# Two-layer attention trunk with latent, forgetting and memory heads

A Trainium2 kernel in Tile, and a series of changes to it. Each change is traced through the code, then its result is given.

The kernel projects normalised tokens in `proj_a` and `proj_b`, stores split or raw operands in DRAM tiles of the `scratch` pool, and then runs attention heads and a gated output projection for each of two layers. Most SBUF space is a set of single-buffer tiles, one per entry of `SLOTS`; a `Box` takes such a tile and hands out views of it. PSUM is one tile named `banks`, and `Banks` and `BankRing` hand out views of its eight banks. Value scales come from `vmax_add`, which keeps a running absolute maximum, and `vmax_scale`, which turns it into a power of two and its inverse. Dependencies are recorded from each access as the code is traced, so the traced order of writes and reads decides what waits for what.

## The inputs

The reference program's inputs, by name, type and shape:

~~~text
x: float32 [1, 2048, 1024]
mem: float32 [1, 256, 1024]
positions: int32 [1, 2048]
norm_pre: float32 [2, 1024]
norm_post: float32 [2, 1024]
mem_norm: float32 [1024]
w_mem_kv: float32 [2, 1024, 512]
w_out: float32 [2, 1024, 1024]
w_in_a: float32 [1, 1024, 1952]
q_norm_a: float32 [1, 384]
kv_norm_a: float32 [1, 256]
w_q_up_a: float32 [1, 384, 1152]
w_kv_up_a: float32 [1, 256, 1536]
w_in_b: float32 [1, 1024, 3596]
b_f: float32 [1, 12]
~~~

## The kernel

This version passes the check below. Parts that the changes do not touch are left out, as marked.

~~~python
import math
from contextlib import ExitStack
import numpy as np
import concourse.bass as bass
import concourse.tile as tile
from concourse import mybir
from concourse._compat import with_exitstack
F32 = mybir.dt.float32
F32R = mybir.dt.float32r
F16 = mybir.dt.float16
BF16 = mybir.dt.bfloat16
I32 = mybir.dt.int32
AF = mybir.ActivationFunctionType
ALU = mybir.AluOpType
AX = mybir.AxisListType
PSUM = bass.MemoryType.PSUM
DRAM = bass.MemoryType.DRAM
P = 128
D = 1024
S = 2048
NT = S // P
KC = D // P
WC = 264
VW = 260
G = 512
NG = S // G
HEADS = 12
DH = 64
NOPE = 64
ROPE = 32
HR = ROPE // 2
QK = NOPE + ROPE
QL = 384
KVL = 256
NMEM = 256
MEMW = 256
MEMH = 4
VC = 2 * DH + 1
NR = 4
FB = NR + 2 * NG
EPS = 1e-6
THETA = 10000.0
LEAD = {0: 5.0, 1: 5.0}
BATCH = 2
AHEAD = 5
MORE_Q = 6
PV_AHEAD = 120
MEM_EARLY = {0: 6, 1: 8}
MEM_FIRST = {0: 4, 1: 4}
MEM_AFTER = {0: (2, 3), 1: (1, 3)}
POOL_SHARE = {"mla": 0.45, "fox": 0.75, "mem": 0.5}
RUNUP = 1.7
ROW_AFTER = 1024
NMS = AHEAD + 2
VALUES_AFTER = 3 * 1024
LOGP = 8.0 * math.log(2.0)
NEG = -1.0e30
SLOTS = {**{f"A{k}": 16384 for k in range(9)}, **{f"R{k}": 8448 for k in range(5)}, "S": 8192, "G": 3168, "Q": 4224}
A_CQ, A_CKV, A_KR, A_QM, A_GATE = 0, 384, 640, 672, 928
B_Q, B_K, B_V, B_F, B_QM, B_GATE = 0, 768, 1536, 2304, 2316, 2572
# ... lines 61 to 71 left out
class Box:
    def __init__(self, pool, *slots, r=False, bufs=1):
        self.bufs, self.tags = bufs, {}
        self.free = [[pool.tile([P, SLOTS[x] // 4], F32R if r else F32, name="b" + x, tag=x, bufs=1), 0] for x in slots]
    def tile(self, shape, dtype, name=None, tag=None, bufs=None):
        tag = tag or name
        if tag not in self.tags:
            n = -(-words(shape, dtype) // 8) * 8
            at = []
            for _ in range(bufs or self.bufs):
                f = next((f for f in self.free if f[0].shape[1] - f[1] >= n), None)
                assert f is not None, (name, 4 * n, [4 * (f[0].shape[1] - f[1]) for f in self.free])
                at.append((f[0], f[1]))
                f[1] += n
            self.tags[tag] = [at, 0]
        t = self.tags[tag]
        t[1] += 1
        mem, at = t[0][(t[1] - 1) % len(t[0])]
        return view(mem, at, shape, dtype, name)
class Ring:
# ... lines 92 to 94 left out
    def pair(self):
        k = self.k % 2
        self.k += 1
        if k == len(self.w):
            self.w.append(tuple(self.K.box(x, r=True).tile([P, KC, WC], F32R, name=n)
                                for x, n in zip(self.slots[k], ("cwh", "cwl"))))
        return self.w[k]
class Stage:
    def __init__(self, K):
        self.K, self.b = K, {}
    def tile(self, shape, dtype, name, tag=None, bufs=None):
        s = "S" if dtype == F32R else "G"
        if s not in self.b:
            self.b[s] = self.K.box(s, r=s == "S", bufs=2 if s == "S" else 3)
        return self.b[s].tile(shape, dtype, name="pst" if s == "S" else "gst")
class Turn:
    def __init__(self, *tiles):
        self.tiles, self.k = list(tiles), 0
    def next(self):
        self.k += 1
        return self.tiles[(self.k - 1) % len(self.tiles)]
# ... lines 116 to 121 left out
    def __init__(self, place):
        self.place, self.t = place, None
# ... lines 124 to 130 left out
    def tile(self, shape, dtype, name=None, tag=None):
        self.k += 1
        return view(self.mem, self.banks[(self.k - 1) % len(self.banks)] * G, shape, dtype, name)
class BankRing:
    def __init__(self, mem, first, n):
        self.mem, self.first, self.n, self.at = mem, first, n, 0
    def tile(self, shape, dtype, name=None, tag=None):
        k = -(-words(shape, dtype) // G)
        if self.at + k > self.n:
            self.at = 0
        b = self.first + self.at
        self.at = (self.at + k) % self.n
        return view(self.mem, b * G, shape, dtype, name)
class Trunk:
    def __init__(self, tc, ins, out):
        self.tc, self.nc, self.i, self.out = tc, tc.nc, ins, out
        self.alt = 0
        self.owed = 0.0
    def hi(self, eng, out, in_, scale=1.0):
        nc = self.nc
        if eng == "act":
# ... lines 152 to 159 left out
    def pool_part(self, share, w):
# ... lines 161 to 163 left out
        return n
    def lo(self, eng, out, in_, hi, scale=1.0):
        nc = self.nc
        e = nc.vector if eng == "dve" else nc.gpsimd
        if hi.dtype == F32R:
            hi = hi.bitcast(F32)
        if isinstance(scale, float) and scale == 1.0:
            e.tensor_tensor(out=out, in0=in_, in1=hi, op=ALU.subtract)
        else:
            e.scalar_tensor_tensor(out=out, in0=in_, scalar=scale, in1=hi, op0=ALU.mult, op1=ALU.subtract)
    def evac(self, out, in_):
        self.alt ^= 1
        if self.alt:
            self.nc.scalar.activation(out, in_, AF.Copy)
        else:
            self.nc.vector.tensor_copy(out, in_)
    def rstd(self, pool, ssq, n, width, bufs=None, out=None):
        nc = self.nc
        v = pool.tile([P, width], F32, name="rs_v", tag="rs_v", bufs=bufs)
        s = pool.tile([P, width], F32, name="rs_s", tag="rs_s", bufs=bufs)
        r = pool.tile([P, width], F32, name="rs_r", tag="rs_r", bufs=bufs)
        t = pool.tile([P, width], F32, name="rs_t", tag="rs_t", bufs=bufs)
        o = pool.tile([P, width], F32, name="rs_o", tag="rs_o", bufs=bufs) if out is None else out
# ... lines 187 to 199 left out
    def constants(self, ctx):
        tc, nc = self.tc, self.nc
        cp = self.cp = ctx.enter_context(tc.tile_pool(name="consts", bufs=1))
        self.pool = ctx.enter_context(tc.tile_pool(name="slots", bufs=1))
        self.psum = ctx.enter_context(tc.tile_pool(name="banks", bufs=1, space=PSUM)).tile([P, 8 * G], F32, name="banks")
        self.sm = ctx.enter_context(tc.tile_pool(name="small", bufs=3))
        idf = cp.tile([P, P], F32, name="idf")
        nc.gpsimd.memset(idf, 0.0)
        nc.gpsimd.affine_select(out=idf, in_=idf, compare_op=ALU.not_equal, fill=1.0, base=0,
                                pattern=[[-1, P]], channel_multiplier=1)
        idr = cp.tile([P, P], F32R, name="idr")
        nc.vector.tensor_copy(idr, idf)
        idb = cp.tile([P, P], BF16, name="idb")
        nc.vector.tensor_copy(idb, idf)
        mkq = cp.tile([P, P], BF16, name="mkq")
        nc.gpsimd.memset(mkq, 0.0)
        nc.gpsimd.affine_select(out=mkq, in_=mkq, compare_op=ALU.is_ge, fill=NEG, base=0,
                                pattern=[[1, P]], channel_multiplier=-1)
        self.mqk = cp.tile([P, P], BF16, name="mqk")
        nc.gpsimd.memset(self.mqk, 0.0)
        nc.gpsimd.affine_select(out=self.mqk, in_=self.mqk, compare_op=ALU.is_ge, fill=NEG, base=0,
                                pattern=[[-1, P]], channel_multiplier=1)
        self.nmw = cp.tile([P, P + 4 * NMS], F32R, name="nmw")
        self.spread = cp.tile([P, NR], F32, name="spread")
        nc.gpsimd.memset(self.spread, 1.0)
        for base in (DH, QK):
            b = slice(base, base + 32)
            for sign in (1, -1):
                nc.gpsimd.affine_select(out=self.spread[b], in_=self.spread[b], compare_op=ALU.is_ge, fill=0.0, base=0,
                                        pattern=[[-sign, NR]], channel_multiplier=sign)
        ones = cp.tile([P, P], F32, name="ones")
        nc.gpsimd.memset(ones, 1.0)
        self.vmax = [cp.tile([P, 1], F32, name=f"vmax{l}") for l in range(4)]
        self.vscale = [cp.tile([P, 2], F32, name=f"vsc{l}") for l in range(4)]
# ... lines 234 to 238 left out
        nc.scalar.activation(cp.tile([P, 1], F32, name="one"), ones[:, 0:1], AF.Sqrt)
        self.idf, self.idr, self.idb, self.mkq, self.ones = idf, idr, idb, mkq, ones
        dp = ctx.enter_context(tc.tile_pool(name="scratch", bufs=1, space=DRAM))
        self.cs = dp.tile([P, 5, 2, S], F32, name="cs")
        self.qs = [dp.tile([P, 2, S], F32, name=f"qs{c}") for c in range(6)]
        self.ks = [dp.tile([P, 2, S], F32, name=f"ks{c}") for c in range(6)]
        self.qrs = dp.tile([HEADS, 2, HR, 2, S], F32, name="qrs")
        self.krs = dp.tile([ROPE, 2, S], F32, name="krs")
        self.qbs = [dp.tile([P, 2, S], F32, name=f"qbs{c}") for c in range(6)]
        self.kbs = [dp.tile([P, 2, S], F32, name=f"kbs{c}") for c in range(6)]
        self.fr = dp.tile([HEADS, FB, S], F32R, name="frd")
        self.vs = [dp.tile([S, HEADS * DH], F32, name=f"vs{l}") for l in range(2)]
        self.vsp = dp.tile([HEADS, P, NT, VC + 1], F16, name="vsp")
        self.qms = [[dp.tile([P, 2, S], F32, name=f"qms{l}_{c}") for c in range(2)] for l in range(2)]
        self.gs = [dp.tile([S, D], F32, name=f"gs{l}") for l in range(2)]
        self.kms = [dp.tile([DH, 2, MEMH, NMEM], F32, name=f"kms{l}") for l in range(2)]
        self.vms = [dp.tile([NMEM, MEMW], F32, name=f"vms{l}") for l in range(2)]
        self.ys = [dp.tile([S, D], F32, name=f"ys{l}") for l in range(2)]
        self.ws = dp.tile([KC, 2, P, D], F32, name="ws")
        self.h1 = [dp.tile([P, D], F32, name=f"h1_{t}") for t in range(NT)]
        self.cos, self.sin = (cp.tile([P, NT, HR], F32, name=x) for x in ("cos", "sin"))
        self.gq = cp.tile([P, 5], F32, name="gq")
        self.ssq = cp.tile([P, 2, NT], F32, name="ssq")
        self.rtok = cp.tile([P, 2, NT], F32, name="rtok")
    def box(self, *slots, r=False, bufs=1):
        return Box(self.pool, *slots, r=r, bufs=bufs)
    def banks(self, *b):
        return Banks(self.psum, *b)
    def hn_tiles(self, a, b):
        return tuple(self.box(x, r=True).tile([P, KC, G], F32R, name="h" + n) for x, n in ((a, "h"), (b, "l")))
    def bcast_row(self, tile_, row_ap):
        self.nc.sync.dma_start(out=tile_, in_=row_ap.partition_broadcast(tile_.shape[0]))
    def norm_t(self, x, out, junk, sp, pp, gain, hi_out, lo_out, rb=None):
        nc = self.nc
        ssq = sp.tile([P, 1], F32, name="nssq", tag="nssq")
# ... lines 274 to 280 left out
        for half in range(2):
            hs = slice(half * 4, half * 4 + 4)
            pt = pp.tile([P, 4, P], F32, name="npt", tag="npt")
# ... lines 284 to 288 left out
    def prologue(self, pt, npt, src, gain, hn, g, HN, xs=None):
        nc = self.nc
        for t in range(4 * g, 4 * g + 4):
            if xs:
                x = xs[t % 4]
            else:
                x = pt.tile([P, D], F32, name="nx", bufs=3)
# ... lines 296 to 301 left out
    def vmax_add(self, l, t):
        nc = self.nc
        m = self.cp.tile([P, 1], F32, name="vmx", tag="vmx", bufs=4)
        nc.vector.tensor_reduce(out=m, in_=t, axis=AX.X, op=ALU.max, apply_absolute_value=True)
        nc.vector.tensor_tensor(out=self.vmax[l], in0=self.vmax[l], in1=m, op=ALU.max)
    def vmax_scale(self, l, psum, tag):
        nc, pool = self.nc, self.cp
        ps = psum.tile([P, P], F32, name="vmt", tag=tag)
        nc.tensor.transpose(ps[0:1, :], self.vmax[l], self.idf)
        m = pool.tile([1, 1], F32, name="vm1", tag="vm1", bufs=1)
        nc.vector.tensor_reduce(out=m, in_=ps[0:1, :], axis=AX.X, op=ALU.max)
        pb = psum.tile([P, P], F32, name="vmb", tag=tag)
        nc.tensor.matmul(pb[:, 0:1], lhsT=self.ones[0:1, :], rhs=m, start=True, stop=True)
        e = pool.tile([P, 1], F32, name="vme", tag="vme", bufs=1)
        nc.vector.tensor_scalar(e, pb[:, 0:1], 1.0e-30, None, op0=ALU.max)
        nc.vector.tensor_scalar(e.bitcast(I32), e.bitcast(I32), 0x7F800000, None, op0=ALU.bitwise_and)
        sc = self.vscale[l]
        nc.vector.reciprocal(sc[:, 0:1], e)
        nc.vector.tensor_scalar(sc[:, 0:1], sc[:, 0:1], 2.0 ** 14, None, op0=ALU.mult)
        nc.vector.tensor_scalar(sc[:, 1:2], e, 2.0 ** -14, None, op0=ALU.mult)
    def rope_tables(self, tp, pp):
        nc, i = self.nc, self.i
        inv = tp.tile([P, HR], F32, name="rinv")
# ... lines 325 to 335 left out
        pi32 = tp.tile([NT, P], I32, name="rpi")
        nc.sync.dma_start(out=pi32, in_=i["positions"][0].rearrange("(t p) -> t p", p=P))
        pf = tp.tile([NT, P], F32, name="rpf")
        nc.vector.tensor_copy(pf, pi32)
        ps = pp.tile([P, NT], F32, name="rps", tag="pp")
        nc.tensor.transpose(ps, pf, self.idf[0:NT, 0:NT])
        pos = tp.tile([P, NT], F32, name="rpos")
        nc.vector.tensor_copy(pos, ps)
        ang = tp.tile([P, NT, HR], F32, name="rang")
        nc.vector.tensor_tensor(out=ang, in0=pos[:, :, None].to_broadcast([P, NT, HR]),
                                in1=inv[:, None, :].to_broadcast([P, NT, HR]), op=ALU.mult)
        for which, dst in (("cos", self.cos), ("sin", self.sin)):
            n = tp.tile([P, NT, HR], F32, name="rn", bufs=1)
            r = tp.tile([P, NT, HR], F32, name="rr", bufs=1)
# ... lines 350 to 360 left out
    def rope_k(self, tp, pp, stp, g):
# ... lines 362 to 364 left out
        a, b = (tp.tile([P, 4, HR], F32, name="kr" + x, bufs=2) for x in "ab")
        o = tp.tile([P, 4, ROPE], F32, name="kro")
# ... lines 367 to 370 left out
        ps = pp.tile([P, G], F32, name="krp")
# ... lines 372 to 374 left out
    def load_raw(self, ring, src, cols):
        raw = []
        for half in range(2):
            w = ring.raw.tile([P, KC // 2, WC], F32, name="cw")
# ... lines 379 to 393 left out
    def mm_t(self, pp, w, off, m, hn, ns=slice(0, G), ps=None):
        wh, wl = w
        hh, hl = hn
        if ps is None:
            ps = pp.tile([P, G], F32, name="pps", tag="pp")
# ... lines 399 to 402 left out
    def sink_split(self, stp, ps, m, dst, n=G, scale=1.0):
        st = stp.tile([P, 2, G], F32R, name="pst", tag="pst", bufs=2)
# ... lines 405 to 408 left out
    def mm_tok(self, pp, w, n, hn, o):
        wh, wl = w
        hh, hl = hn
        ps = pp.tile([P, G], F32, name="vps", tag="pp")
# ... lines 413 to 415 left out
    def gate_chunk(self, env, l, c, w, g):
# ... lines 417 to 419 left out
        for j in range(4):
            t = 4 * g + j
            ps = self.mm_tok(pp, w, 2 * P + kw, hn[g], slice(j * P, (j + 1) * P))
            st = stp.tile([P, WC], F32, name="gst", tag="gst", bufs=3)
# ... lines 424 to 440 left out
    def chunks_in_turn(self, ring, jobs, split):
        raw = {}
        W = {}
# ... lines 444 to 446 left out
        def prep(k):
            if k < len(jobs):
                W[k] = self.split_chunk(ring, raw.pop(k), *split)
                load(k + 1)
        return load, prep, W
    def proj_a(self):
# ... lines 453 to 462 left out
        def latent(c):
            s_id, members = (0, (0, 1, 2)) if c < 3 else (1, (3, 4))
            def sink(stp, ps, m, g):
                self.sink_split(stp, ps, m, self.cs[:, c, :, g * G:(g + 1) * G], scale=self.gq[:, c:c + 1])
                sq = sqp.tile([P, G], F32, name="sq")
# ... lines 468 to 473 left out
                pq = npt.tile([P, 4], F32, name="pssq")
# ... lines 475 to 479 left out
        def cols(*c):
            return (w, c)
        A, B = cols((0, 2 * P)), cols((2 * P, 3 * P), (A_QM, A_QM + P))
# ... lines 483 to 501 left out
        def pgain():
            if not gain:
                gain.append(pt.tile([P, D], F32, name="pgain", bufs=1))
# ... lines 505 to 507 left out
        xs = [first.tile([P, D], F32, name=f"nx{t}") for t in range(4)]
# ... lines 509 to 519 left out
        for g in range(NG):
            if g + 1 < NG:
                self.prologue(pt, npt, src, pgain, hn, g + 1, HN)
            else:
                load(0)
                self.rope_tables(self.box("A8"), pp)
            self.run_chunk(env, am, wa, g, 1 + (g == 0))
            if g == NG - 1:
                prep(0)
            self.run_chunk(env, bm, wb, g)
        for k, (_, run) in enumerate(jobs[:-2]):
            prep(k + 1)
            if k == 1:
                kt = self.box("Q")
                self.krt = kt.tile([P, NT, ROPE], F32, name="krt")
# ... lines 535 to 537 left out
            if k == 0:
                box["mem"] = self.mem_norm(npt)
        prep(len(jobs) - 1)
        up = self.up_start(pp)
        for g in (1, 2, 3, 0):
            for c in (2, 3):
                self.gate_chunk(env, 0, c, W[len(jobs) - 4 + c], g)
            self.rope_k(kt, pp, stp, g)
            up[g]()
    def mem_norm(self, npt):
        nc, i = self.nc, self.i
        mp, xp, gp = self.box("A8", r=True), self.box("Q"), self.box("G")
        mh = mp.tile([P, KC, NMEM], F32R, name="mh")
        ml = mp.tile([P, KC, NMEM], F32R, name="ml")
        for t in range(NMEM // P):
            x = xp.tile([P, D], F32, name="mx_")
            nc.sync.dma_start(out=x, in_=i["mem"][0, t * P:(t + 1) * P, :])
            def part(n):
                gn = gp.tile([P, G], F32, name="mgain")
                self.bcast_row(gn, i["mem_norm"][n:n + G])
                return gn
            gain = [lambda n=n: part(n) for n in range(0, D, G)]
            o = slice(t * P, (t + 1) * P)
            self.norm_t(x, x, ml[:, :, o], self.sm, npt, gain, mh[:, :, o], ml[:, :, o])
        return mh, ml
    def mem_k(self, env, l, wt, mem):
# ... lines 564 to 568 left out
    def mem_v(self, env, l, wt, mem, npt):
        stp, pp, _ = env
        for t in range(NMEM // P):
            o = slice(t * P, (t + 1) * P)
            ps = self.mm_tok(pp, wt, MEMW, mem, o)
            st = stp.tile([P, WC], F32, name="mvst", tag="gst", bufs=3)
# ... lines 575 to 577 left out
        self.vmax_scale(2 + l, npt, "npt")
    def up_start(self, pp):
        nc, i = self.nc, self.i
        B = {}
        def box(name, r=False):
            if name not in B:
                B[name] = self.box(name, r=r)
            return B[name]
        def part(name, c):
            n = 384 if name == "qr" else 768
            slot = dict(kn="A1", kv="A2", qn=("A3", "A3", "A4"), qr=("A3", "A5", "A7"))[name]
            b = box(slot if isinstance(slot, str) else slot[c], True)
            return tuple(b.tile([P, n], F32R, name=f"w{name}{x}{c}") for x in "hl")
        W = dict(kn=[], kv=[], qn=[], qr=[])
        cq = ((("A5", 2), ("A4", 2), ("A5", 1)), (("R1", 2), ("R2", 2), ("R3", 1)), (("A8", 2), ("A8", 2), ("Q", 1)))
        self.up = dict(W=W, cur={}, box=box)
        def c_load(g):
            out = {}
            for (slot, n), a in zip(cq[g % 3], (3, 0, 2)):
                ct = box(slot, True).tile([P, n, 2, G], F32R, name=f"uct{a}")
# ... lines 598 to 601 left out
        def tables(g, pp):
# ... lines 603 to 605 left out
            for nm, j in (("rk", 1), ("rq", 0), ("c", None), ("s", None)):
                if j is None:
                    t = box("A0").tile([P, 4, 8, HR], F32, name="ux")
                    tab = (self.cos if nm == "c" else self.sin)[:, ts]
                    nc.gpsimd.tensor_tensor(out=t, in0=tab[:, :, None, :].to_broadcast([P, 4, 8, HR]), in1=rq, op=ALU.mult)
                ps = pp.tile([P, G], F32, name="upt")
# ... lines 612 to 615 left out
                o = box(("R4", "R0")[g % 2]).tile([P, G], F32, name="ut" + nm)
# ... lines 617 to 629 left out
        def w_kv():
            for c in range(2):
                w = box("A0").tile([P, HEADS * (NOPE + DH)], F32, name="uw", bufs=2).rearrange("p (h d) -> p h d", h=HEADS)
# ... lines 633 to 638 left out
        def w_q(c):
            w = box("A0").tile([P, HEADS * (NOPE + DH)], F32, name="uw")[:, 0:HEADS * QK].rearrange("p (h d) -> p h d", h=HEADS)
# ... lines 641 to 651 left out
    def up_a(self):
# ... lines 653 to 656 left out
        raw = [box("A0").tile([P, HEADS * (NOPE + DH)], F32, name="uw")[:, 0:2 * G] for _ in range(2)]
        own = [s2p.tile([P, 2, G], F32R, name=f"us{k}") for k in range(3)]
        s2s = Turn(*own, *(x.bitcast(F32R).rearrange("p (a n) -> p a n", a=2) for x in raw))
        for g in range(NG):
# ... lines 661 to 668 left out
            def up_mm(nm, m, lo_c):
                ps = pp.tile([P, G], F32, name="upp", tag="upp")
# ... lines 671 to 684 left out
            for t in range(4):
                tsl = slice(t * P, (t + 1) * P)
                rt = self.rtok[:, 1, 4 * g + t:4 * g + t + 1]
                st = vp.tile([P, HEADS * DH], F32, name="usv", tag="usv")
                for n in range(2):
                    ns = slice(n * 384, (n + 1) * 384)
                    ps = pv.tile([P, 384], F32, name="upv", tag="upv")
# ... lines 692 to 702 left out
            for m in range(6):
                ps = up_mm("kn", m, 3)
                st = stp.tile([P, G], F32, name="ust", tag="ust")
# ... lines 706 to 709 left out
            for m in range(6):
                ps = up_mm("qn", m, 0)
                st = stp.tile([P, G], F32, name="ust", tag="ust")
                nc.vector.tensor_tensor(out=st, in0=ps, in1=rq, op=ALU.mult)
                up_split("dve" if m % 3 else "pool", st, (slice(0, P), self.qs[m][:, :, sl]))
                if m == 1:
                    x1, x2 = up_mm("qr", 0, 0), up_mm("qr", 1, 0)
                    for k, (u, v, op) in enumerate(((x1, x2, ALU.subtract), (x2, x1, ALU.add))):
                        t1 = stp.tile([P, G], F32, name="ut1", tag="ut1", bufs=2)
                        t2 = stp.tile([P, G], F32, name="ut2", tag="ut2", bufs=2)
# ... lines 720 to 723 left out
                elif m == 3:
                    x = up_mm("qr", 2, 0)
                    lo_, hi_ = slice(0, 64), slice(64, P)
                    t1 = stp.tile([P, G], F32, name="ut1", tag="ut1", bufs=2)
                    t2 = stp.tile([P, G], F32, name="ut2", tag="ut2", bufs=2)
# ... lines 729 to 734 left out
    def proj_b(self, hn0):
# ... lines 736 to 743 left out
        fl = sq.tile([P, NT, HEADS], F32, name="flog")
# ... lines 745 to 747 left out
        def value(ch):
            def run(wt):
                for t in range(NT):
                    ps = self.mm_tok(pp, wt, VW, hn[t // 4], slice((t % 4) * P, (t % 4) * P + P))
                    nv = min(VW, HEADS * DH - ch * VW)
                    st = stp.tile([P, WC], F32, name="vst", tag="gst", bufs=3)
                    self.evac(st[:, 0:nv], ps[:, 0:nv])
                    self.vmax_add(1, st[:, 0:nv])
                    nc.scalar.dma_start(out=self.vs[1][t * P:(t + 1) * P, ch * VW:ch * VW + nv], in_=st[:, 0:nv])
                    if nv < VW:
                        nc.vector.tensor_copy(fl[:, t, :], ps[:, nv:VW])
# ... lines 759 to 772 left out
        wb = self.split_chunk(ring, self.load_raw(ring, *B))
        for g in range(NG):
            if g + 1 < NG:
                self.prologue(self.xbox, npt, lambda t: self.h1[t], self.gpre, hn, g + 1, HN)
            else:
                load(0)
            self.run_chunk(env, am, wa, g)
            if g == NG - 1:
                prep(0)
            self.run_chunk(env, bm, wb, g)
        for k, (_, run) in enumerate(jobs[:-2]):
            prep(k + 1)
            run(W[k])
            if k == 2:
                self.vmax_scale(1, npt, "npt")
                self.forget(sq, self.box("A6"), npt, fl)
                vbox = self.box("A6")
            if 2 < k < 6:
                for c in (2 * k - 6, 2 * k - 5):
                    self.vsplit(vbox, c)
            if k == 5:
                wbox = self.box("A6", bufs=2)
            if k > 5:
                for c in (2 * k - 12, 2 * k - 11):
# ... lines 797 to 806 left out
    def vsplit(self, box, c):
        nc = self.nc
        n = NT // 2
        for a in (0, n):
            v = box.tile([P, n, 2 * DH], F32, name="vsr", bufs=2)
            nc.sync.dma_start(out=v, in_=self.vs[1][a * P:(a + n) * P, 2 * c * DH:2 * (c + 1) * DH].rearrange("(t p) d -> p t d", p=P))
            for j in range(2):
                st = box.tile([P, n, VC + 1], F16, name="vss", bufs=3)
                x, sc = v[:, :, j * DH:(j + 1) * DH], self.vscale[1][:, 0:1]
                nc.gpsimd.memset(st[:, :, 2 * DH:VC + 1], 1.0)
                self.hi("pool", st[:, :, DH:2 * DH], x, scale=sc)
                self.lo("dve", st[:, :, 0:DH], x, st[:, :, DH:2 * DH], scale=sc)
                nc.scalar.dma_start(out=self.vsp[2 * c + j, :, a:a + n], in_=st)
    def presplit(self, box, c):
        if c >= KC:
            return
        w = box.tile([P, D], F32, name="wsr")
        h, lo = (box.tile([P, D], F32R, name="ws" + x, bufs=1) for x in "hl")
        self.nc.sync.dma_start(out=w, in_=self.i["w_out"][1, c * P:(c + 1) * P, :])
        self.hi("pool", h, w)
        self.lo("dve", lo, w, h)
        for k, x in enumerate((h, lo)):
            self.nc.scalar.dma_start(out=self.ws[c, k], in_=x.bitcast(F32))
    def forget(self, tp, tb, fpp, fl):
        nc, i = self.nc, self.i
        bf = tp.tile([P, HEADS], F32, name="fbf")
        self.bcast_row(bf, i["b_f"][0])
        z = tp.tile([P, NT, HEADS], F32, name="fz")
        nc.vector.tensor_tensor(out=z, in0=fl, in1=bf[:, None, :].to_broadcast([P, NT, HEADS]), op=ALU.add)
        a = tp.tile([P, NT, HEADS], F32, name="fa")
        nc.vector.tensor_scalar(a, z, -1.0, None, op0=ALU.mult)
        nc.vector.tensor_tensor(out=a, in0=a, in1=z, op=ALU.min)
        nc.scalar.activation(a, a, AF.Exp)
        nc.scalar.activation(a, a, AF.Ln, bias=1.0)
        nc.vector.tensor_scalar(z, z, 0.0, None, op0=ALU.min)
        lf = z
        nc.vector.tensor_tensor(out=lf, in0=z, in1=a, op=ALU.subtract)
        cum = tp.tile([P, NT, HEADS], F32, name="fcum")
        nc.vector.memset(cum[:, 0, :], 0.0)
        for t in range(1, NT):
            nc.vector.tensor_tensor(out=cum[:, t, :], in0=cum[:, t - 1, :], in1=lf[:, t - 1, :], op=ALU.add)
        tri = tp.tile([P, P], F32, name="ftri")
        nc.gpsimd.memset(tri, 1.0)
        nc.gpsimd.affine_select(out=tri, in_=tri, compare_op=ALU.is_ge, fill=0.0, base=0,
                                pattern=[[1, P]], channel_multiplier=-1)
        F = tb.tile([HEADS, S], F32, name="fF")
        for g in range(NG):
            ps = fpp.tile([HEADS, G], F32, name="fps", tag="npt")
            for j in range(4):
                t = g * 4 + j
                o = ps[:, j * P:(j + 1) * P]
                nc.tensor.matmul(o, lhsT=lf[:, t, :], rhs=tri, start=True, stop=False)
                nc.tensor.matmul(o, lhsT=cum[:, t, :], rhs=self.ones, start=False, stop=True)
            nc.vector.tensor_copy(F[:, g * G:(g + 1) * G], ps)
        one = tb.tile([HEADS, G], F32R, name="fone")
        nc.vector.tensor_copy(one, self.ones[0:HEADS, 0:1].to_broadcast([HEADS, G]))
        for b in range(NG):
            sl = slice(b * G, (b + 1) * G)
            for r in range(NR):
                nc.gpsimd.dma_start(out=self.fr[:, r, sl], in_=one)
            for g in range(NG):
                d = tb.tile([HEADS, G], F32, name="fd", tag="fd")
                nc.vector.tensor_scalar(d, F[:, sl], F[:, g * G:g * G + 1], -math.sqrt(DH), op0=ALU.subtract, op1=ALU.mult)
                dh = tb.tile([HEADS, G], F32R, name="fdh", tag="fdh")
                nc.vector.tensor_copy(dh, d)
                dl = tb.tile([HEADS, G], F32R, name="fdl", tag="fdl")
                self.lo("dve", dl, d, dh)
                nc.gpsimd.dma_start(out=self.fr[:, NR + 2 * g, sl], in_=dh)
                nc.gpsimd.dma_start(out=self.fr[:, NR + 1 + 2 * g, sl], in_=dl)
    def load_r(self, dst, src):
        self.nc.sync.dma_start(out=dst.bitcast(F32), in_=src)
    def att_start(self, l):
        nc, B = self.nc, self.box
        if l == 0:
            km, ph, pl, pa, pb, sp, qq = B("R1", r=True), B("R2"), B("R3"), B("R4"), B("A0"), B("Q"), B("A8", r=True)
            pfs, vmp, vrp, nrp, ymp, qqs = (pa, pb, pb), sp, pa, pa, pb, (qq,) * 4
        else:
            km, ph, pa, ymp, qq = B("A4", r=True), B("A5"), B("A7"), B("A1"), B("R4", r=True)
            pl, pfs, vmp, vrp, nrp, sp, qqs = ph, (pa,) * 3, ymp, ymp, pa, pa, (km, km, qq, qq)
        ap = self.ap = {}
        self.k_t = {"m": km.tile([P, 2, MEMH * NMEM], F32R, name="km")}
        self.v_t = {"m": vmp.tile([P, MEMH * NMEM // P, VC + 1], F16, name="vm")}
        ap["ph"] = Turn(*(ph.tile([P, 2 * G], F16, name=f"ph{k}") for k in range(4)))
        ap["pl"] = Turn(*(pl.tile([P, 2 * G], F16, name=f"pl{k}") for k in range(4)))
        ap["pf"] = Turn(*(b.tile([P, 2 * G], F32, name=f"pf{k}") for k, b in enumerate(pfs)))
        ap["qq"] = Turn(*(Later(lambda b=b, k=k: b.tile([P, 2, G], F32R, name=f"qq{k}")) for k, b in enumerate(qqs)))
        ap["ymp"], ap["sp"] = ymp, sp
        ap["ym"] = Turn(*(ymp.tile([P, 4, 2 * DH], F32, name=f"ym{k}") for k in range(4)))
        ap["vrm"] = Turn(vrp.tile([P, MEMH * NMEM // P, DH], F32, name="vrm"))
# ... lines 896 to 899 left out
        mem = self.mem_head = Head(self, l, "mem", 0)
        self.mem_units = [Unit(self, l, mem, h, g) for h in range(MEMH) for g in range(NG)]
        first = [self.mem_units.pop(0) for _ in range(MEM_EARLY[l])]
        for u in first:
            u.q = ap["qq"].next()
        run_early(mem, first)
    def k_ones(self, j):
        k = self.k_t[j]
        row = k[DH:DH + NR, 1] if j == "m" else k[QK:QK + NR, 0] if self.l == 0 else None
        if row is not None:
            for b in range(0, row.shape[-1], G):
                at = DH if j == "m" else QK
                self.hi("pool", row[:, b:b + G], self.ones[at:at + NR, 0:1].to_broadcast([NR, G]))
    def v_ones(self, j):
        self.nc.gpsimd.memset(self.v_t[j][:, :, 2 * DH:VC + 1], 1.0)
    def kv_place(self, j, k, v):
        self.k_t[j] = k.tile([P, 2, S], F32R, name="k" + j)
        self.v_t[j] = v.tile([P, NT, VC + 1], F16, name="v" + j)
        self.k_ones(j)
        if self.l == 0:
            self.v_ones(j)
    def att_head(self):
        l, B = self.l, self.box
        self.v0 = B("A2" if l == 0 else "A8")
        self.kv_place("0", B("A1" if l == 0 else "A2", r=True), self.v0)
        if l == 0:
            self.ap["vr"] = Turn(self.v0.tile([P, NT, 2 * DH], F32, name="vraw"))
# ... lines 927 to 929 left out
    def attention(self):
        nc, l, ap, B = self.nc, self.l, self.ap, self.box
        nb = DH + FB
        v0, yb = self.v0, B("A6" if l == 0 else "R0")
        ap["y"] = Turn(*(yb.tile([P, 4, 2 * DH], F32, name=f"y{k}") for k in range(4)))
        self.kv_place("1", B("A3" if l == 0 else "A6", r=True), yb if l == 0 else B("Q"))
        ap["pm"], ap["ps"], ap["pv"] = self.banks(1, 2, 3), BankRing(self.psum, 4, 4), self.banks(0)
        gb, fewer = B("G"), None
        more = (v0, yb, gb, ap["sp"]) if l == 0 else (ap["ymp"], gb, v0, v0)
        for k, b in enumerate(more):
            ap[("ph", "pl")[k % 2]].tiles.append(b.tile([P, 2 * G], F16, name=f"more{k}"))
        if l:
            fewer = (10, 0.6, lambda: [ap[x].keep(5) for x in ("ph", "pl")])
        if l:
            qa = B("R1", r=True)
            ap["qa"] = Turn(*(Later(lambda k=k: qa.tile([P, G], F32R, name=f"qa{k}")) for k in range(4)))
            qb = B("A3", r=True), B("A0", r=True)
            self.qb_t = [qb[j // NG].tile([nb, 2, G], F32R, name=f"qb{j}") for j in range(2 * NG)]
            for g in range(NG):
                ind = v0.tile([FB, G], F32, name="ind")
                nc.gpsimd.memset(ind, 1.0)
                for lo_b, hi_b in ((-(NR + 2 * g), 0), (0, NR + 1 + 2 * g)):
                    nc.gpsimd.affine_select(out=ind, in_=ind, compare_op=ALU.is_ge, fill=0.0, base=lo_b + hi_b,
                                            pattern=[[0, G]], channel_multiplier=1 if lo_b else -1)
                for j in (g, g + NG):
                    nc.vector.tensor_copy(self.qb_t[j][DH:nb], ind[:, None, :].to_broadcast([nb - DH, 2, G]))
        heads = [self.head0] + [Head(self, l, "mla" if l == 0 else "fox", h) for h in range(1, HEADS)]
# ... lines 957 to 965 left out
        def later(slot, shape, k):
            def place():
                if slot not in boxes:
                    boxes[slot] = B(slot, r=True)
                return boxes[slot].tile(shape, F32R, name=f"q{slot}{k}")
# ... lines 971 to 985 left out
        W = self.W = {}
        slots = ("A4", "A4", "A5", "A5", "A7", "A7", "R0", "S") if l == 0 else ("R2", "R3", "R4", "S", "A2", "A2", "A8", "A8")
        wb = {}
        def tiles(c):
            if slots[c] not in wb:
                wb[slots[c]] = B(slots[c], r=True)
            W[c] = tuple(wb[slots[c]].tile([P, D], F32R, name=f"ow{x}{c}") for x in "hl")
# ... lines 993 to 1015 left out
    def out_proj(self, l, resid, dst):
# ... lines 1017 to 1022 left out
        gain = xp.tile([P, D], F32, name="ogain")
        self.bcast_row(gain, i["norm_post"][l])
        if l == 0:
            self.xbox = B("A6")
            gpre = self.gpre = self.xbox.tile([P, D], F32, name="ogpre")
            self.bcast_row(gpre, i["norm_pre"][1])
        def z_prep(t):
            gt = gb.tile([P, D], F32, name="ogt", bufs=2)
            yt = gb.tile([P, D], F32, name="oyt", bufs=2)
# ... lines 1032 to 1034 left out
            for half in range(2):
                hs = slice(half * 4 * P, half * 4 * P + 4 * P)
                nc.gpsimd.tensor_tensor(out=gt[:, hs], in0=gt[:, hs], in1=yt[:, hs], op=ALU.mult)
                pt = pt_.tile([P, 4, P], F32, name="opt", tag="opt")
# ... lines 1039 to 1041 left out
                zh = zb.tile([P, 4, P], F32R, name="ozh", bufs=4)
                zl = zb.tile([P, 4, P], F32R, name="ozl", bufs=4)
# ... lines 1044 to 1048 left out
        for t in range(NT):
# ... lines 1050 to 1052 left out
            ps = po.tile([P, D], F32, name="ops", tag="ops")
            last = l == 1 and t == NT - 1
            halves = (slice(0, G), slice(G, D))
            h = xp.tile([P, D], F32, name="oh")
            nc.sync.dma_start(out=h, in_=resid(t))
            o = xp.tile([P, D], F32, name="oo", bufs=2)
            ssq = sp.tile([P, 2], F32, name="ossq", bufs=3)
            for cols in ([[x] for x in halves] if last else [halves]):
# ... lines 1061 to 1067 left out
                if last:
                    ns = cols[0]
                    n = ns.start // G
                    o2 = xp.tile([P, D], F32, name="oo", bufs=2) if n == 0 else o2
# ... lines 1072 to 1086 left out
            if l == 0 and t < 4:
                xn = self.xbox.tile([P, D], F32, name="nx", bufs=3)
# ... lines 1089 to 1092 left out
def run_early(mem, objs):
    K = mem.K
    for _, f, _ in mem.prep():
        f()
    pend = []
    def rows(u):
        for f, _ in u.max_closures():
            f()
        u.nm_row()
    def ends(m):
        while len(pend) > m:
            o, s, box, _ = pend.pop(0)
            with K.tc.high_priority(offset=PV_AHEAD):
                o.pv_steps([(s, box)])
            o.finish()
    for u in objs[:3]:
        u.q_dma()
    for u in objs[:2]:
        rows(u)
    for k, u in enumerate(objs):
        if k + 3 < len(objs):
            objs[k + 3].q_dma()
        if k + 2 < len(objs):
            rows(objs[k + 2])
        for pre, f, _ in u.main_closures():
            pre()
            f(pend)
        ends(1)
    ends(0)
def run_units(heads, objs, extra=(), fewer=None):
    K = heads[0].K
# ... lines 1124 to 1193 left out
    def close():
        while ends:
            ends.pop(0).finish()
    def values(i, done=False):
        while pend:
            o = pend[0][1]
# ... lines 1200 to 1243 left out
    def prep(self):
        K, nc, l, h, ap = self.K, self.K.nc, self.l, self.h, self.K.ap
        kind = self.kind
        r = slice((h % 2) * DH, (h % 2) * DH + DH)
        n = NT if kind != "mem" else MEMH * NMEM // P
        w = n * P
        sl = "m" if kind == "mem" else str(h % 2)
        kt, vt = K.k_t[sl], K.v_t[sl]
        s = self
        def k_dma(c):
            if kind == "mla":
                K.load_r(kt[0:NOPE, :, c], K.ks[h // 2][r, :, c])
                if h < 2:
                    K.load_r(kt[NOPE:QK, :, c], K.krs[:, :, c])
                return
            src = K.kbs[h // 2][r] if kind == "fox" else K.kms[l].rearrange("p a m n -> p a (m n)")
            K.load_r(kt[0:DH, :, c], src[:, 0:1, c].to_broadcast([DH, 2, c.stop - c.start]))
            K.load_r(kt[DH:P, 0, c], src[:, 1, c])
        def v_dma(a, b):
            if kind == "mem":
                s.v = ap["vrm"].next()
                nc.sync.dma_start(out=s.v[:, 0:n, :].rearrange("p (t h) d -> p t (h d)", h=MEMH),
                                  in_=K.vms[l].rearrange("(t p) c -> p t c", p=P))
            elif h % 2 == 0:
                if a == 0:
                    K.v_pair = ap["vr"].next()
                v = K.v_pair[:, a:b]
                nc.sync.dma_start(out=v, in_=K.vs[l][a * P:b * P, h * DH:(h + 2) * DH].rearrange("(t p) d -> p t d", p=P))
        def k_const():
            if kind == "fox":
                K.load_r(kt[DH:DH + FB, 1], K.fr[h].bitcast(F32))
        def v_load(a, b):
            nc.sync.dma_start(out=vt[:, a:b], in_=K.vsp[h, :, a:b])
        def v_raw(a, b):
            return s.v[:, a:b] if kind == "mem" else K.v_pair[:, a:b, (h % 2) * DH:(h % 2 + 1) * DH]
        def v_hi(a, b):
            K.hi("act", vt[:, a:b, DH:2 * DH], v_raw(a, b), scale=s.vsc[:, 0:1])
        def v_lo(a, b):
            K.lo("dve", vt[:, a:b, 0:DH], v_raw(a, b), vt[:, a:b, DH:2 * DH], scale=s.vsc[:, 0:1])
        self.kt, self.vt = (kt[:, 0], kt[:, 1]), vt
        if kind == "mem":
            return [(0, f, False) for f in (lambda: v_dma(0, n), lambda: k_dma(slice(0, w)), lambda: v_hi(0, n), lambda: v_lo(0, n))]
        out = [(0.04, k_const, True)]
        for k in range(NG):
            t = n // NG
            ab = (k * t, k * t + t)
            if kind == "fox":
                out.append((k if h < 1 else 0.3 + 0.1 * k, lambda ab=ab: v_load(*ab), False))
            else:
                for at, f in ((0.18 + 0.03 * k, v_dma), (0.4 + 0.08 * k, v_hi), (0.46 + 0.08 * k, v_lo)):
                    out.append((k if h < 1 else at, lambda f=f, ab=ab: f(*ab), False))
            out.append((k if h < 1 else 0.05 + 0.1 * k, lambda k=k: k_dma(slice(k * G, k * G + G)), True))
        out.sort(key=lambda x: x[0])
        return out
class Unit:
# ... lines 1299 to 1338 left out
    def max_closures(self):
# ... lines 1340 to 1342 left out
        def start():
            self.nms = 4 * (K.nmk % NMS)
            K.nmk += 1
            self.nmv = K.nmw[:, P + self.nms:P + self.nms + 4]
        def reduce(to, ps, negate):
            nc.vector.tensor_reduce(out=to, in_=ps, axis=AX.X, op=ALU.max, negate=negate)
        if not self.causal:
            w = self.nk * P
            for t in range(0, 4, G // w):
                def f(t=t):
                    (q, qr), (k, kr) = self.mx_ops
                    if t == 0:
                        start()
                    ps = ap["pm"].tile([P, G // w, w], F32, name="pm", tag="pm")
                    for j in range(G // w):
                        nc.tensor.matmul(ps[:, j], lhsT=q[0:qr, (t + j) * P:(t + j + 1) * P], rhs=k[0:kr, self.k0 * P:self.k0 * P + w],
                                         start=True, stop=True)
                    reduce(self.nmv[:, t:t + G // w], ps, True)
                out.append((f, G))
            self.nchunk = 1
            return out
        self.nchunk = g + 1
        for t in range(4):
            nk = (4 * g + t + 1) * P
            for c in range(self.nchunk):
                def f(t=t, nk=nk, c=c):
                    (q, qr), (k, kr) = self.mx_ops
                    if t == 0 and c == 0:
                        start()
                        if self.nchunk > 1:
                            self.mx = K.sm.tile([P, 4, NG], F32, name="mx", tag="mx", bufs=AHEAD + 2)
                    x = c * G
                    w = min(G, nk - x)
                    ps = ap["pm"].tile([P, w], F32, name="pm", tag="pm")
                    diag = x + w == nk
                    if diag:
                        nc.tensor.matmul(ps[:, w - P:w], lhsT=K.idb, rhs=K.mqk, start=True, stop=False, skip_group_check=True)
                    nc.tensor.matmul(ps, lhsT=q[0:qr, t * P:(t + 1) * P], rhs=k[0:kr, x:x + w],
                                     start=not diag, stop=True, skip_group_check=diag)
                    if self.nchunk == 1:
                        reduce(self.nmv[:, t:t + 1], ps, True)
                    else:
                        reduce(self.mx[:, t, c:c + 1], ps, False)
                out.append((f, min(G, nk - c * G)))
        return out
    def nm(self):
        if self.nchunk > 1:
            self.K.nc.vector.tensor_reduce(out=self.nmv, in_=self.mx[:, :, 0:self.nchunk], axis=AX.X, op=ALU.max, negate=True)
    def nm_row(self):
        K, nc = self.K, self.K.nc
        at, end = self.at, self.at + NR
        ps = K.ap["pm"].tile([end, P], F32, name="pn", tag="pm")
        a = P - at + self.nms
        nc.tensor.matmul(ps, lhsT=K.nmw[:, a:a + end], rhs=K.idr, start=True, stop=True)
        nc.vector.tensor_tensor(out=self.nmrow.rearrange("r (t q) -> r t q", t=NR),
                                in0=ps[at:end, None, :].to_broadcast([NR, NR, P]), in1=K.spread[at:end, :, None].to_broadcast([NR, NR, P]), op=ALU.mult)
        self.has_row = True
    def steps(self):
        g = self.g
        steps = []
        if self.causal:
            for j in range(0, 4 * g, 2):
                steps.append([(j, 0, 0, G, False), (j + 1, G, 0, G, False)])
            d = 4 * g
            steps.append([(d, 0, 0, G, True), (d + 1, G, P, G - P, True), (d + 3, 2 * G - P, 3 * P, P, True)])
# ... lines 1408 to 1429 left out
    def flow(self, blocks, box):
        K, nc, ap = self.K, self.K.nc, self.K.ap
        w = box["w"] = max(b[1] + b[3] for b in blocks)
        ps = ap["ps"].tile([P, 2 * G], F32, name="ps", tag="ps")
# ... lines 1434 to 1446 left out
    def s_bank(self, blocks, half, box, ps=None):
# ... lines 1448 to 1450 left out
        if ps is None:
            ps = K.ap["ps"].tile([P, G], F32, name="ps", tag="ps")
# ... lines 1453 to 1493 left out
    def pv_steps(self, steps):
        K, nc = self.K, self.K.nc
        v = self.hd.vt
        if self.pv is None:
            self.pv = K.ap["pv"].tile([P, 4, DH + 1], F32, name="pv", tag="pv")
# ... lines 1499 to 1508 left out
    def finish(self):
        K, nc, g, h = self.K, self.K.nc, self.g, self.h
        iv = self.hd.vsc[:, 1:2]
        r = K.sm.tile([P, 4], F32, name="r4", tag="r4", bufs=3)
# ... lines 1513 to 1523 left out
def trunk_kernel(ctx, tc, ins, out):
    K = Trunk(tc, ins, out)
# ... lines 1526 to 1549 left out
_INS = ["x", "mem", "positions", "norm_pre", "norm_post", "mem_norm", "w_mem_kv", "w_out",
        "w_in_a", "q_norm_a", "kv_norm_a", "w_q_up_a", "w_kv_up_a", "w_in_b", "b_f"]
def kernel(**inputs):
# ... lines 1553 to 1556 left out
    for name in _INS:
        a = np.ascontiguousarray(inputs[name])
        arrays[f"in_{name}_dram"] = a
        args[name] = nc.dram_tensor(f"in_{name}_dram", a.shape, mybir.dt.from_np(a.dtype), kind="ExternalInput").ap()
    out = nc.dram_tensor("out_0_dram", (1, S, D), F32, kind="ExternalOutput").ap()
# ... lines 1562 to 1566 left out
~~~

## The check

Each version is built for the chip and then run in the instruction-level simulator with its race detector on. The run must end, and the outputs must be finite and agree with the reference within bounds. A version can fail by a data race (a PSUM bank conflict among them), a semaphore race, a deadlock, NaN or inf, wrong values, a read of memory that it has not written, or a refusal by the build. The simulator fills memory that was never written with NaN and refuses most reads of bytes that still belong to an earlier tile. Tile gives a tile its slot at its first write; tiles of one tag take their slots in the order in which the code first writes them, while other ready work may be reordered; a deadlock over slots is found when the kernel is built.

## Change 1, to the kernel above

This one passes the check and is taken as given; some later changes start from it.

~~~diff
--- before.py
+++ after.py
@@ -45,6 +45,7 @@
 AHEAD = 5
 MORE_Q = 6
 PV_AHEAD = 120
+EARLY_AHEAD = 1500
 MEM_EARLY = {0: 6, 1: 8}
 MEM_FIRST = {0: 4, 1: 4}
 MEM_AFTER = {0: (2, 3), 1: (1, 3)}
@@ -215,10 +216,6 @@
         nc.gpsimd.memset(mkq, 0.0)
         nc.gpsimd.affine_select(out=mkq, in_=mkq, compare_op=ALU.is_ge, fill=NEG, base=0,
                                 pattern=[[1, P]], channel_multiplier=-1)
-        self.mqk = cp.tile([P, P], BF16, name="mqk")
-        nc.gpsimd.memset(self.mqk, 0.0)
-        nc.gpsimd.affine_select(out=self.mqk, in_=self.mqk, compare_op=ALU.is_ge, fill=NEG, base=0,
-                                pattern=[[-1, P]], channel_multiplier=1)
         self.nmw = cp.tile([P, P + 4 * NMS], F32R, name="nmw")
         self.spread = cp.tile([P, NR], F32, name="spread")
         nc.gpsimd.memset(self.spread, 1.0)
@@ -537,11 +534,15 @@
             run(W[k])
             if k == 0:
                 box["mem"] = self.mem_norm(npt)
+            if k == 5:
+                self.vmax_scale(2, npt, "npt")
         prep(len(jobs) - 1)
         up = self.up_start(pp)
         for g in (1, 2, 3, 0):
             for c in (2, 3):
                 self.gate_chunk(env, 0, c, W[len(jobs) - 4 + c], g)
+            if g == 1:
+                self.vmax_scale(3, npt, "npt")
             self.rope_k(kt, pp, stp, g)
             up[g]()
     def mem_norm(self, npt):
@@ -575,7 +576,6 @@
             self.evac(st[:, 0:MEMW], ps[:, 0:MEMW])
             self.vmax_add(2 + l, st[:, 0:MEMW])
             self.nc.scalar.dma_start(out=self.vms[l][o, :], in_=st[:, 0:MEMW])
-        self.vmax_scale(2 + l, npt, "npt")
     def up_start(self, pp):
         nc, i = self.nc, self.i
         B = {}
@@ -783,17 +783,17 @@
         for k, (_, run) in enumerate(jobs[:-2]):
             prep(k + 1)
             run(W[k])
-            if k == 2:
+            if k == 3:
                 self.vmax_scale(1, npt, "npt")
                 self.forget(sq, self.box("A6"), npt, fl)
                 vbox = self.box("A6")
-            if 2 < k < 6:
-                for c in (2 * k - 6, 2 * k - 5):
+            if 3 < k < 7:
+                for c in (2 * k - 8, 2 * k - 7):
                     self.vsplit(vbox, c)
-            if k == 5:
+            if k == 6:
                 wbox = self.box("A6", bufs=2)
-            if k > 5:
-                for c in (2 * k - 12, 2 * k - 11):
+            if k > 6:
+                for c in range(3 * (k - 7), 3 * (k - 6)):
                     self.presplit(wbox, c)
         prep(len(jobs) - 1)
         for g in (1, 2, 3, 0):
@@ -902,7 +902,8 @@
         first = [self.mem_units.pop(0) for _ in range(MEM_EARLY[l])]
         for u in first:
             u.q = ap["qq"].next()
-        run_early(mem, first)
+        with self.tc.high_priority(offset=EARLY_AHEAD):
+            run_early(mem, first)
     def k_ones(self, j):
         k = self.k_t[j]
         row = k[DH:DH + NR, 1] if j == "m" else k[QK:QK + NR, 0] if self.l == 0 else None
@@ -935,6 +936,12 @@
         self.kv_place("1", B("A3" if l == 0 else "A6", r=True), yb if l == 0 else B("Q"))
         ap["pm"], ap["ps"], ap["pv"] = self.banks(1, 2, 3), BankRing(self.psum, 4, 4), self.banks(0)
         gb, fewer = B("G"), None
+        mb, jb = (v0, yb) if l == 0 else (ap["sp"],) * 2
+        mqk = self.mqk = mb.tile([P, G], BF16, name="mqk")
+        ap["mj"] = Turn(jb.tile([P, G], BF16, name="mj"))
+        nc.gpsimd.memset(mqk, 0.0)
+        nc.gpsimd.affine_select(out=mqk[:, G - P:G], in_=mqk[:, G - P:G], compare_op=ALU.is_ge, fill=NEG, base=0,
+                                pattern=[[-1, P]], channel_multiplier=1)
         more = (v0, yb, gb, ap["sp"]) if l == 0 else (ap["ymp"], gb, v0, v0)
         for k, b in enumerate(more):
             ap[("ph", "pl")[k % 2]].tiles.append(b.tile([P, 2 * G], F16, name=f"more{k}"))
@@ -1359,7 +1366,6 @@
                                          start=True, stop=True)
                     reduce(self.nmv[:, t:t + G // w], ps, True)
                 out.append((f, G))
-            self.nchunk = 1
             return out
         self.nchunk = g + 1
         for t in range(4):
@@ -1369,25 +1375,23 @@
                     (q, qr), (k, kr) = self.mx_ops
                     if t == 0 and c == 0:
                         start()
-                        if self.nchunk > 1:
-                            self.mx = K.sm.tile([P, 4, NG], F32, name="mx", tag="mx", bufs=AHEAD + 2)
+                        self.mx = K.sm.tile([P, 4, NG], F32, name="mx", tag="mx", bufs=AHEAD + 2)
                     x = c * G
                     w = min(G, nk - x)
                     ps = ap["pm"].tile([P, w], F32, name="pm", tag="pm")
-                    diag = x + w == nk
-                    if diag:
-                        nc.tensor.matmul(ps[:, w - P:w], lhsT=K.idb, rhs=K.mqk, start=True, stop=False, skip_group_check=True)
-                    nc.tensor.matmul(ps, lhsT=q[0:qr, t * P:(t + 1) * P], rhs=k[0:kr, x:x + w],
-                                     start=not diag, stop=True, skip_group_check=diag)
-                    if self.nchunk == 1:
-                        reduce(self.nmv[:, t:t + 1], ps, True)
+                    nc.tensor.matmul(ps, lhsT=q[0:qr, t * P:(t + 1) * P], rhs=k[0:kr, x:x + w], start=True, stop=True)
+                    to = self.mx[:, t, c:c + 1]
+                    if x + w == nk:
+                        nc.vector.tensor_tensor_reduce(out=ap["mj"].next()[:, 0:w], in0=ps, in1=K.mqk[:, G - w:G], scale=1.0,
+                                                       scalar=-3.0e38, op0=ALU.add, op1=ALU.max, accum_out=to)
                     else:
-                        reduce(self.mx[:, t, c:c + 1], ps, False)
+                        reduce(to, ps, False)
                 out.append((f, min(G, nk - c * G)))
         return out
     def nm(self):
-        if self.nchunk > 1:
-            self.K.nc.vector.tensor_reduce(out=self.nmv, in_=self.mx[:, :, 0:self.nchunk], axis=AX.X, op=ALU.max, negate=True)
+        if not self.causal:
+            return
+        self.K.nc.vector.tensor_reduce(out=self.nmv, in_=self.mx[:, :, 0:self.nchunk], axis=AX.X, op=ALU.max, negate=True)
     def nm_row(self):
         K, nc = self.K, self.K.nc
         at, end = self.at, self.at + NR
~~~

## Change 2, to the kernel above

~~~diff
--- before.py
+++ after.py
@@ -862,8 +862,7 @@
         nc.vector.tensor_copy(one, self.ones[0:HEADS, 0:1].to_broadcast([HEADS, G]))
         for b in range(NG):
             sl = slice(b * G, (b + 1) * G)
-            for r in range(NR):
-                nc.gpsimd.dma_start(out=self.fr[:, r, sl], in_=one)
+            nc.gpsimd.dma_start(out=self.fr[:, 0, sl], in_=one)
             for g in range(NG):
                 d = tb.tile([HEADS, G], F32, name="fd", tag="fd")
                 nc.vector.tensor_scalar(d, F[:, sl], F[:, g * G:g * G + 1], -math.sqrt(DH), op0=ALU.subtract, op1=ALU.mult)
@@ -871,8 +870,8 @@
                 nc.vector.tensor_copy(dh, d)
                 dl = tb.tile([HEADS, G], F32R, name="fdl", tag="fdl")
                 self.lo("dve", dl, d, dh)
-                nc.gpsimd.dma_start(out=self.fr[:, NR + 2 * g, sl], in_=dh)
-                nc.gpsimd.dma_start(out=self.fr[:, NR + 1 + 2 * g, sl], in_=dl)
+                nc.gpsimd.dma_start(out=self.fr[:, 1 + 2 * g, sl], in_=dh)
+                nc.gpsimd.dma_start(out=self.fr[:, 2 + 2 * g, sl], in_=dl)
     def load_r(self, dst, src):
         self.nc.sync.dma_start(out=dst.bitcast(F32), in_=src)
     def att_start(self, l):
~~~

The change makes `forget` write one row of ones to `self.fr` instead of `NR`, and stores the `dh` and `dl` rows from row 1 on. Two things are to be checked: whether every one of the `FB` rows that `k_const` loads from `K.fr[h]` has been written, and whether the row positions match those of `ind` in `qb_t` and of `nmrow`.

`self.fr` is made as `[HEADS, FB, S]`, and `FB = NR + 2 * NG` is 4 + 8 = 12 rows per head. For each column block, `forget` now stores `one` to row 0, and for `g` from 0 to 3 it stores `dh` to row `1 + 2 * g` and `dl` to row `2 + 2 * g`. Those are rows 0 to 8, nine rows over all of `S`. `k_const` runs `K.load_r(kt[DH:DH + FB, 1], K.fr[h].bitcast(F32))`, which copies all twelve. Rows 9, 10 and 11 have not been written by `forget` for any head, so the load reads the NaN fill. Waiting cannot help, because no store to those rows is pending.

The row positions break as well. `ind` keeps rows `NR + 2 * g` and `NR + 1 + 2 * g`, so for `g` = 0 it selects rows 4 and 5, which now hold `dl` of block 1 and `dh` of block 2. That would give wrong logits on a chip too, but the load of `K.fr[h]` comes before any matmul that uses these rows, so the unwritten rows are met first.

Verdict: it produces NaN or inf.

Result: the version produced NaN or inf.

~~~text
NonfiniteError: frd_141 has 6144 nan elements, 25%
~~~

## Change 3, on top of change 1

~~~diff
--- before.py
+++ after.py
@@ -902,8 +902,7 @@
         first = [self.mem_units.pop(0) for _ in range(MEM_EARLY[l])]
         for u in first:
             u.q = ap["qq"].next()
-        with self.tc.high_priority(offset=EARLY_AHEAD):
-            run_early(mem, first)
+        run_early(mem, first)
     def k_ones(self, j):
         k = self.k_t[j]
         row = k[DH:DH + NR, 1] if j == "m" else k[QK:QK + NR, 0] if self.l == 0 else None
~~~

The change calls `run_early` in `att_start` at ordinary priority, without the `high_priority(offset=EARLY_AHEAD)` block. Two things are to be checked: whether the early memory units' tiles and banks can be taken and released without a cycle of waits at that priority, and whether their reads of `kms`, `vms` and `vscale` are ordered after the writes by tracked dependencies and not by priority.

`run_early` takes 6 units for layer 0 and 8 for layer 1, with `q_dma` three ahead, `rows` two ahead and `ends(1)` leaving at most one entry in `pend`. Its PSUM tiles are views of the single `banks` tile, so reusing a bank is a tracked dependency and not a slot grant. Its boxes sit on `bufs=1` tiles, and each tag grants its slots in code order. Priority only chooses among ready instructions. As the next taker of each tag is fixed, issuing one ready instruction never takes a slot from another, so whether everything finishes does not depend on the choice. The version it starts from has the same instructions, dependencies and grant order, and it builds; no cycle of waits exists here.

`v_dma` reads `K.vms[l]`, `k_dma` reads `K.kms[l]`, and `v_hi` and `finish` read `vsc`. These are tiles of `scratch` and `consts`, so each read's dependency on its writer is recorded when the read is traced. The diff removes only the `with` around the call and leaves that order alone. The reads still wait for completed writes.

Verdict: it passes the check.

Result: the version passed the check.

## Change 4, on top of change 1

~~~diff
--- before.py
+++ after.py
@@ -576,6 +576,7 @@
             self.evac(st[:, 0:MEMW], ps[:, 0:MEMW])
             self.vmax_add(2 + l, st[:, 0:MEMW])
             self.nc.scalar.dma_start(out=self.vms[l][o, :], in_=st[:, 0:MEMW])
+        self.vmax_scale(2 + l, npt, "npt")
     def up_start(self, pp):
         nc, i = self.nc, self.i
         B = {}
~~~

The change puts `vmax_scale(2 + l, npt, "npt")` back at the end of `mem_v`, while `proj_a` keeps its later calls for 2 and 3. Two things are to be checked: whether the repeated `vm1`, `vme` and `npt` tiles get their slots and banks without a cycle of waits, and whether the second write of each `vscale` gives the same values before any reader.

Each call of `vmax_scale` writes `m` with `tensor_reduce`, and the matmul into `pb` is its last reader. It writes `e` from `pb`, and the final `tensor_scalar` into `sc[:, 1:2]` is its last reader. Both tags have `bufs=1`, so for these two tiles a repeated call waits only for the preceding call's instructions, all traced earlier and none waiting on the repeat. `vmt` and `vmb` are views from `npt`, read inside the call, so bank reuse is a tracked wait on earlier instructions too. No tag is new and no bytes are added. The chain of waits runs one way.

In `mem_v` the loop makes `NMEM // P` = 2 calls of `self.vmax_add(2 + l, ...)` before the added line, so that call sees both blocks. `vmax_scale` only reads `self.vmax[l]`. Of the two calls for an index, the one traced last is either this one or one that follows it and finds the same maximum, which gives the same power of two. A memory head's `v_hi` and `finish` read `vsc`, and they are traced after the calls of `vmax_scale` that write it, so they come after a complete scale; a rewrite waits for earlier readers and stores identical values.

Verdict: it passes the check.

Result: the version passed the check.
